# A change to a kernel

A Trainium2 kernel in Tile for eight cores. Each change is traced through the code before it is run; then its result is given, and at the end why.

## The inputs

From the reference program:

~~~python
D_MODEL = 2048
BATCH = 1
SEQ = 256
DEPTH = 2
N_MIXERS = 2
CONV_WIDTH = 31
SSM_GROUP = 16
SSM_GROUPS = D_MODEL // SSM_GROUP
SSM_STATE = 64
D_FF = 4 * D_MODEL
N_CONV_LAYERS = (DEPTH + 1) // 2
N_SSM_LAYERS = DEPTH // 2
EPS = 1e-6
DT_MIN = 1e-3
DT_MAX = 1e-1
kernel_name = "interleaved_conformer_conv_s5_hybrid"
~~~

The reference program's inputs, by name, type and shape, before any split over the cores:

~~~text
x: bfloat16 [1, 256, 2048]
mix_norm: bfloat16 [2, 2048]
conv_w_in: bfloat16 [1, 2048, 4096]
conv_b_in: bfloat16 [1, 4096]
conv_dw: bfloat16 [1, 31, 2048]
conv_dw_b: bfloat16 [1, 2048]
conv_ln_g: bfloat16 [1, 2048]
conv_ln_b: bfloat16 [1, 2048]
conv_w_out: bfloat16 [1, 2048, 2048]
conv_b_out: bfloat16 [1, 2048]
ssm_lambda_re: bfloat16 [1, 128, 64]
ssm_lambda_im: bfloat16 [1, 128, 64]
ssm_log_dt: bfloat16 [1, 128]
ssm_b_re: bfloat16 [1, 128, 64, 16]
ssm_b_im: bfloat16 [1, 128, 64, 16]
ssm_c_re: bfloat16 [1, 128, 16, 64]
ssm_c_im: bfloat16 [1, 128, 16, 64]
ssm_d: bfloat16 [1, 2048]
ssm_w_glu: bfloat16 [1, 2048, 4096]
mlp_norm: bfloat16 [2, 2048]
mlp_w_up: bfloat16 [2, 2048, 8192]
mlp_w_down: bfloat16 [2, 8192, 2048]
final_norm: bfloat16 [2048]
~~~

## The kernel

This version passes the check below.

~~~python
import math
import ml_dtypes
import numpy as np
from concourse import bass, mybir
F32 = mybir.dt.float32
BF = mybir.dt.bfloat16
A = mybir.AluOpType
AF = mybir.ActivationFunctionType
D = 2048
EPS = 1e-6
CORES = ("core_a", "core_b", "hbm")
G8 = [list(range(8))]
TAPS = 31
MAGIC = 12582912.0
TWO_PI = 2.0 * math.pi
def input_shard_spec():
    return {
        "conv_dw": (None, None, CORES),
        "conv_dw_b": (None, CORES),
        "conv_ln_g": (None, CORES),
        "conv_ln_b": (None, CORES),
        "conv_b_out": (None, CORES),
        "conv_w_out": (None, None, CORES),
        "mlp_norm": (None, CORES),
        "final_norm": (CORES,),
        "ssm_lambda_re": (None, CORES, None),
        "ssm_lambda_im": (None, CORES, None),
        "ssm_log_dt": (None, CORES),
        "ssm_b_re": (None, CORES, None, None),
        "ssm_b_im": (None, CORES, None, None),
        "ssm_c_re": (None, CORES, None, None),
        "ssm_c_im": (None, CORES, None, None),
        "ssm_d": (None, CORES),
        "mlp_w_up": (None, None, CORES),
        "mlp_w_down": (None, CORES, None),
    }
def const_table():
    p = np.arange(128)
    cols = {}
    parts = []
    at = 0
    def add(name, arr):
        nonlocal at
        cols[name] = (at, at + arr.shape[1])
        parts.append(arr.astype(np.float32))
        at += arr.shape[1]
    add("ident", np.eye(128))
    add("tokmask", (p[:, None] % 8 == np.arange(8)[None, :]))
    add("chunk", (p[:, None] // 8 == np.arange(16)[None, :]))
    add("tau", np.broadcast_to(np.concatenate([np.arange(9), np.arange(7, -1, -1)]), (128, 17)))
    add("n32", np.broadcast_to(np.arange(32), (128, 32)))
    add("eye16", (p[:, None] == np.arange(16)[None, :]))
    z = np.zeros((128, 1136))
    z[p, 112 + 128 * (p // 16) + p % 16] = 1.0
    return (np.concatenate(parts, 1).astype(ml_dtypes.bfloat16), cols, z.astype(ml_dtypes.bfloat16))
class Side:
    def __init__(self, gen, first=0, stride=1):
        self.gen, self.left, self.stride, self.done = gen, first, stride, False
    def step(self):
        if self.done:
            return
        if self.left > 0:
            self.left -= 1
            return
        v = next(self.gen, StopIteration)
        if v is StopIteration:
            self.done = True
        else:
            self.left = (self.stride if v is None else v) - 1
    def rest(self):
        run(self.gen)
        self.done = True
def weave(main, *sides, steps=10 ** 9):
    sides = [x if isinstance(x, Side) else Side(*x) for x in sides]
    for _ in range(steps):
        for x in sides:
            x.step()
        if next(main, StopIteration) is StopIteration:
            return
def run(g, n=10 ** 9):
    for _ in range(n):
        if next(g, StopIteration) is StopIteration:
            return
def kernel(tc, ins, outs):
    from contextlib import ExitStack
    with ExitStack() as es:
        es.enter_context(tc.manual_schedule())
        body(es, tc, ins, outs)
def body(es, tc, ins, outs):
    nc = tc.nc
    out = outs[0]
    V, S, P, T = nc.vector, nc.scalar, nc.gpsimd, nc.tensor
    ctab, ccols, etab = const_table()
    cdram = nc.inline_tensor(ctab, name="ctab")
    edram = nc.inline_tensor(etab, name="etab")
    ncol = ctab.shape[1]
    per = es.enter_context(tc.sbuf_pool(name="per", bufs=1))
    wp = es.enter_context(tc.sbuf_pool(name="wts", bufs=40))
    tmp = es.enter_context(tc.sbuf_pool(name="tmp", bufs=2))
    t1p = es.enter_context(tc.sbuf_pool(name="t1p", bufs=5))
    ps = es.enter_context(tc.psum_pool(name="ps", bufs=4))
    pss = es.enter_context(tc.psum_pool(name="pss", bufs=4))
    bufA = [per.tile([128, 8, 256], BF, name=f"bufA{h}") for h in range(2)]
    bufB = [per.tile([128, 8, 256], BF, name=f"bufB{h}") for h in range(2)]
    stLN = [per.tile([128, 256], F32, name=f"stLN{h}") for h in range(2)]
    stat = [[per.tile([128, 128], F32, name=f"stat{q}_{h}") for h in range(2)] for q in range(2)] * 2
    xt = [per.tile([128, D], BF, name=f"xt{h}", tag=f"xt{h}") for h in range(2)]
    nc.sync.dma_start(out=xt[0][:], in_=ins["x"][0, 0:128, :])
    cst = per.tile([128, ncol], BF, name="cst")
    S.dma_start(out=cst[:], in_=cdram[:, :])
    C = {k: cst[:, a:b] for k, (a, b) in ccols.items()}
    prA = per.tile([16, 128], BF, name="prA")
    S.dma_start(out=prA[:], in_=ins["mix_norm"][0, :].rearrange("(t p) -> t p", p=128))
    prB = per.tile([66, 128], BF, name="prB")
    S.dma_start(out=prB[4:66, :], in_=ins["conv_dw"][0].rearrange("k (t p) -> (k t) p", p=128))
    prC = per.tile([12, 128], BF, name="prC")
    prD = per.tile([20, 128], BF, name="prD")
    pid_pl = nc.gpsimd.partition_id()
    two = lambda ap: ap.rearrange("(t p) -> t p", p=128)
    P.dma_start(out=prB[0:2, :], in_=two(ins["conv_b_in"][0, bass.ds(pid_pl * 256, 256)]))
    P.dma_start(out=prB[2:4, :], in_=two(ins["conv_b_in"][0, bass.ds(pid_pl * 256 + 2048, 256)]))
    for nm, r0 in (("conv_dw_b", 0), ("conv_ln_g", 2), ("conv_ln_b", 4), ("conv_b_out", 6), ("mlp_norm", 8)):
        P.dma_start(out=prC[r0:r0 + 2, :], in_=two(ins[nm][0, :]))
    P.dma_start(out=prC[10:12, :], in_=two(ins["mix_norm"][1, bass.ds(pid_pl * 256, 256)]))
    P.dma_start(out=prD[0:2, :], in_=two(ins["mlp_norm"][1, :]))
    P.dma_start(out=prD[2:4, :], in_=two(ins["final_norm"][:]))
    for r0, nm in ((4, "ssm_lambda_re"), (12, "ssm_lambda_im")):
        P.dma_start(out=prD[r0:r0 + 8, :].rearrange("g (q s) -> g q s", q=2),
                    in_=ins[nm][0].rearrange("(q g) s -> g q s", q=2))
    ldt8 = per.tile([8, 2], BF, name="ldt8")
    P.dma_start(out=ldt8[:], in_=ins["ssm_log_dt"][0, :].rearrange("(q g) -> g q", q=2))
    for h in range(2):
        P.memset(stLN[h][:], 0.0)
        for q in range(2):
            P.memset(stat[q][h][:], 0.0)
    pid_sp = nc.sync.partition_id()
    chain = []
    def paced(i):
        if len(chain) >= 3:
            tc.add_manual_dep(
                i.ins, chain[-3].ins.name,
                mybir.DependencyInfo(mybir.DependencyClass.Sync, mybir.DependencyReason.DATA),
                reason="pace")
        chain.append(i)
    def wload(name, shape, src):
        t = wp.tile(shape, BF, name=name, tag="wt")
        paced(nc.sync.dma_start(out=t[:], in_=src))
        return t
    def load_glu(w, nm, between=None):
        tiles = []
        for q in range(4):
            tiles.append([wload(f"{nm}{q}{s}", [128, 4, 256],
                                w[0, q * 512:(q + 1) * 512, bass.ds(pid_sp * 256 + 2048 * s, 256)].rearrange(
                                    "(k p) c -> p k c", p=128)) for s in range(2)])
            if q == 0 and between:
                between()
        return tiles
    def load_up(l, between=None):
        tiles = [[], []]
        for mh in range(2):
            for kk in range(8):
                if between:
                    between()
                tiles[mh].append(wload(
                    f"up{l}_{mh}_{kk}", [128, 2, 512],
                    ins["mlp_w_up"][l, kk * 256:(kk + 1) * 256, mh * 512:(mh + 1) * 512].rearrange(
                        "(k p) c -> p k c", p=128)))
        return tiles
    def load_dn(l, tiles, lo, hi):
        for i in range(lo, hi):
            k, c = divmod(i, 2)
            tiles.append(wload(f"dn{l}_{k}_{c}", [128, 1024],
                               ins["mlp_w_down"][l, k * 128:(k + 1) * 128, c * 1024:(c + 1) * 1024]))
        return tiles
    win = load_glu(ins["conv_w_in"], "win", lambda: nc.sync.dma_start(out=xt[1][:], in_=ins["x"][0, 128:256, :]))
    wout = [wload(f"wout{q}", [128, 4, 256],
                  ins["conv_w_out"][0, q * 512:(q + 1) * 512, :].rearrange("(k p) n -> p k n", p=128))
            for q in range(4)]
    xo = [per.tile([128, 256], BF, name=f"xo{h}") for h in range(2)]
    bre = per.tile([128, 8, 16], BF, name="bre")
    bim = per.tile([128, 8, 16], BF, name="bim")
    crow = per.tile([128, 2, 2, 64], BF, name="crow")
    dB = per.tile([16, 256], BF, name="dB")
    E = per.tile([128, 1136], BF, name="E")
    late = []
    for t_, nm in ((bre, "ssm_b_re"), (bim, "ssm_b_im")):
        for q in range(2):
            late.append((t_[64 * q:64 * q + 64], ins[nm][0, 8 * q:8 * q + 8].rearrange("g s c -> s g c")))
    for ri, nm in enumerate(("ssm_c_re", "ssm_c_im")):
        late.append((crow[:, ri], ins[nm][0].rearrange("(t g) c s -> (g c) t s", t=2)))
    for h in range(2):
        late.append((xo[h][:], ins["x"][0, h * 128:(h + 1) * 128, bass.ds(pid_sp * 256, 256)]))
    late.append((dB[:], ins["ssm_d"][0, :].partition_broadcast(16)))
    late.append((E[:], edram[:, :]))
    def small_load():
        if late:
            o_, i_ = late.pop(0)
            nc.sync.dma_start(out=o_, in_=i_)
    up0 = load_up(0, small_load)
    dn0 = load_dn(0, [], 0, 12)
    onesb = per.tile([128, 128], BF, name="onesb")
    V.memset(onesb[:], 1.0)
    ones = per.tile([128, 128], F32, name="ones")
    V.memset(ones[:], 1.0)
    nhalf = per.tile([128, 1], F32, name="nhalf")
    V.memset(nhalf[:], -0.5)
    magic = per.tile([128, 1], F32, name="magic")
    V.memset(magic[:], MAGIC)
    quart = per.tile([128, 1], F32, name="quart")
    V.memset(quart[:], 0.25)
    vp = per.tile([128, 2, 30 + 256], BF, name="vp")
    V.memset(vp[:, :, 0:30], 0.0)
    Qp = per.tile([128, 8, 2, 2, 144], BF, name="Qp")
    V.memset(Qp[:], 0.0)
    ident = C["ident"]
    identf = per.tile([128, 128], F32, name="identf")
    V.tensor_copy(identf[:], ident)
    def psm(shape, dt=F32):
        return pss.tile(shape, dt, tag="sm", name="sm")
    def big():
        return ps.tile([128, 4, 128], F32, tag="mm", name="mm")
    def flat(ap):
        return ap.rearrange("p t f -> p (t f)")
    def gather(dst, src):
        s = sems.pop(0)
        n = cc.remote_dma_broadcast_einops(dst, src, remote_sem=s, repeat="R p f -> S p R f")
        cc.wait_inc(s, n, acquire=[dst])
    def gather_rows(dst, src, f):
        s = sems.pop(0)
        n = cc.remote_dma_broadcast_einops(dst[0:8, 0:f], src, remote_sem=s, repeat="R p f -> S (R p) f")
        cc.wait_inc(s, n, acquire=[dst[0:8, 0:f]])
    def scatter(dst, src):
        s = sems.pop(0)
        n = cc.remote_dma_broadcast_einops(dst, src, remote_sem=s, rearrange="R p S f -> S p R f")
        cc.wait_inc(s, n, acquire=[dst])
    pA = psm([128, 16], BF)
    T.transpose(pA[:], prA[:], ident[0:16, 0:16])
    gA = per.tile([128, 16], F32, name="gA")
    V.tensor_copy(gA[:], pA[:])
    hT = [per.tile([128, 16, 128], BF, name=f"hT{h}", tag=f"hT{h}") for h in range(2)]
    rx = [per.tile([128, 128], F32, name=f"rx{h}") for h in range(2)]
    ssx = [per.tile([128, 2], F32, name=f"ssx{h}") for h in range(2)]
    def transposed(h):
        for q in range(4):
            pt = psm([128, 4, 128], BF)
            for k in range(4):
                T.transpose(pt[:, k], xt[h][:, (4 * q + k) * 128:(4 * q + k + 1) * 128], ident)
            if q % 2 == 0:
                V.tensor_tensor(hT[h][:, 4 * q:4 * q + 4], pt[:],
                                gA[:, 4 * q:4 * q + 4].unsqueeze(2).to_broadcast([128, 4, 128]), A.mult)
            else:
                for k in range(4):
                    S.mul(hT[h][:, 4 * q + k], pt[:, k], gA[:, 4 * q + k:4 * q + k + 1])
            yield
    def row_scale(h):
        junk = tmp.tile([128, D], BF, name="junk", tag="b4")
        ss = ssx[h]
        S.activation(junk[:], xt[h][:], AF.Square, accum_out=ss[:, 0:1])
        P.tensor_scalar(ss[:, 1:2], ss[:, 0:1], 1.0 / D, EPS, A.mult, A.add)
        P.tensor_tensor(ss[:, 1:2], ss[:, 1:2], nhalf[:], A.pow)
        yield
        dg = t1p.tile([128, 128], F32, name="dgr", tag="t05")
        S.mul(dg[:], identf[:], ss[:, 1:2])
        yield
        p_ = psm([128, 128])
        T.matmul(p_[:], ones[:], dg[:], start=True, stop=True)
        S.copy(rx[h][:], p_[:])
    run(transposed(0))
    pB = psm([128, 66], BF)
    T.transpose(pB[:], prB[:], ident[0:66, 0:66])
    pbT = per.tile([128, 66], F32, name="pbT")
    V.tensor_copy(pbT[:], pB[:])
    hb = per.tile([128, 2], F32, name="hb")
    V.tensor_scalar(hb[:], pbT[:, 2:4], 0.5, None, A.mult)
    rs0, rs1 = row_scale(0), row_scale(1)
    shared = [b[:] for b in bufA + bufB + stLN] + [stat[q][h][:] for q in range(2) for h in range(2)]
    cc = es.enter_context(tc.collective(replica_groups=G8, shared_outs=shared, sems=28))
    sems = list(cc.sems)
    diag = per.tile([128, 2, TAPS, 128], BF, name="diag")
    def diags():
        for i in range(2 * TAPS):
            t, k = divmod(i, TAPS)
            c = pbT[:, 4 + 2 * k + t:5 + 2 * k + t]
            if i % 8 == 5:
                S.mul(diag[:, t, k], ident, c)
            elif i % 8 == 7 and i < 50:
                P.tensor_scalar(diag[:, t, k], ident, c, None, A.mult)
            else:
                V.tensor_scalar(diag[:, t, k], ident, c, None, A.mult)
            if i % 4 == 3:
                yield
    dgen = diags()
    xoT = []
    pcT = per.tile([128, 32], F32, name="pcT")
    def late_params(part):
        src, n, at = ((prC, 12, 0), (prD, 20, 12))[part]
        pC = psm([128, n], BF)
        T.transpose(pC[:], src[:], ident[0:n, 0:n])
        V.tensor_copy(pcT[:, at:at + n], pC[:])
    def residual():
        for h in range(2):
            pt = psm([128, 2, 128], BF)
            for t in range(2):
                T.transpose(pt[:, t], xo[h][:, t * 128:(t + 1) * 128], ident)
            xT = per.tile([128, 2, 128], F32, name=f"xoT{h}")
            S.copy(xT[:], pt[:])
            xoT.append(xT)
    col = lambda r: pcT[:, r:r + 1]
    M = {}
    def prep_dt():
        ldr = per.tile([8, 2, 64], BF, name="ldr")
        P.tensor_copy(ldr[:], ldt8[:].unsqueeze(2).to_broadcast([8, 2, 64]))
        yield
        pl = psm([128, 8], BF)
        T.transpose(pl[:], ldr[:].rearrange("p q s -> p (q s)"), ident[0:8, 0:8])
        dt = per.tile([128, 8], F32, name="dt")
        S.activation(dt[:], pl[:], AF.Exp)
        M["dt"] = dt
    bc = lambda ap, n: ap.unsqueeze(2).to_broadcast([128, 8, n])
    cb = lambda nm, n: C[nm].unsqueeze(1).to_broadcast([128, 8, n])
    def prep_angles():
        lr, li, dt = pcT[:, 16:24], pcT[:, 24:32], M["dt"]
        rt = per.tile([128, 16, 8], F32, name="rt")
        r = lambda i: rt[:, i]
        Lm = per.tile([128, 8, 17], F32, name="Lm")
        P.tensor_tensor(r(0), lr, dt[:], A.mult)
        P.tensor_tensor(Lm[:], bc(r(0), 17), cb("tau", 17), A.mult)
        P.tensor_tensor(r(1), li, dt[:], A.mult)
        P.tensor_scalar(r(1), r(1), 1.0 / TWO_PI, None, A.mult)
        mg = magic[:].to_broadcast([128, 8])
        def wrap(x, scratch, m):
            P.tensor_tensor(scratch, x, m, A.add)
            P.tensor_tensor(scratch, scratch, m, A.subtract)
            P.tensor_tensor(x, x, scratch, A.subtract)
        wrap(r(1), r(2), mg)
        P.tensor_scalar(r(3), r(1), 8.0, None, A.mult)
        wrap(r(3), r(2), mg)
        M["rt"], M["Lm"] = rt, Lm
        mgn = magic[:].unsqueeze(2).to_broadcast([128, 8, 17])
        qn = quart[:].unsqueeze(2).to_broadcast([128, 8, 17])
        sc = t1p.tile([128, 8, 17], F32, name="sctau", tag="t1k")
        ang = per.tile([128, 2, 8, 17], F32, name="angtau")
        P.tensor_tensor(ang[:, 0], bc(r(1), 17), cb("tau", 17), A.mult)
        wrap(ang[:, 0], sc[:], mgn)
        P.tensor_tensor(ang[:, 1], ang[:, 0], qn, A.add)
        wrap(ang[:, 1], sc[:], mgn)
        M["L"] = ang
    def prep_turns():
        sc = t1p.tile([128, 8, 32], F32, name="scn32", tag="t1k")
        rot = per.tile([128, 2, 8, 32], F32, name="rot")
        def wrap(x):
            V.tensor_scalar(sc[:], x, MAGIC, None, A.add)
            V.tensor_scalar(sc[:], sc[:], MAGIC, None, A.subtract)
            V.tensor_tensor(x, x, sc[:], A.subtract)
        V.tensor_tensor(rot[:, 0], bc(M["rt"][:, 3], 32), cb("n32", 32), A.mult)
        wrap(rot[:, 0])
        yield
        V.tensor_scalar(rot[:, 1], rot[:, 0], 0.25, None, A.add)
        wrap(rot[:, 1])
        yield
        S.activation(rot[:], rot[:], AF.Sin, scale=TWO_PI)
        yield
        snq = per.tile([128, 2, 8, 32], F32, name="snq")
        V.tensor_scalar(snq[:, 0], rot[:, 0], -1.0, None, A.mult)
        V.tensor_copy(snq[:, 1], rot[:, 0])
        M.update(rot=rot, snq=snq)
    def prep_funcs():
        Lm = M["Lm"]
        S.activation(Lm[:], Lm[:], AF.Exp)
        one = tmp.tile([1, 1], F32, name="one")
        S.activation(one[:], nhalf[0:1, :], AF.Silu)
        S.activation(M["L"][:], M["L"][:], AF.Sin, scale=TWO_PI)
    def prep_factors():
        rt, Lm, L = M["rt"], M["Lm"], M["L"]
        lr, li = pcT[:, 16:24], pcT[:, 24:32]
        r = lambda i: rt[:, i]
        Ls, Lc = L[:, 0], L[:, 1]
        V.tensor_tensor(Lc, Lc, Lm[:], A.mult)
        V.tensor_tensor(Ls, Ls, Lm[:], A.mult)
        V.tensor_tensor(r(6), lr, lr, A.mult)
        V.tensor_tensor(r(7), li, li, A.mult)
        V.tensor_scalar(r(4), Lc[:, :, 1], -1.0, None, A.add)
        V.tensor_copy(r(5), Ls[:, :, 1])
        V.tensor_tensor(r(6), r(6), r(7), A.add)
        V.tensor_tensor(r(8), r(4), lr, A.mult)
        V.tensor_tensor(r(9), r(5), li, A.mult)
        V.reciprocal(r(6), r(6))
        V.tensor_tensor(r(10), r(5), lr, A.mult)
        V.tensor_tensor(r(11), r(4), li, A.mult)
        V.tensor_tensor(r(8), r(8), r(9), A.add)
        V.tensor_tensor(r(10), r(10), r(11), A.subtract)
        V.tensor_tensor(r(8), r(8), r(6), A.mult)
        V.tensor_tensor(r(10), r(10), r(6), A.mult)
        kre, kim = r(8), r(10)
        yield
        Bf = per.tile([128, 2, 8, 16], F32, name="Bf")
        t1 = t1p.tile([128, 8, 16], F32, name="bt1", tag="t05")
        t2 = t1p.tile([128, 8, 16], F32, name="bt2", tag="t05")
        P.tensor_tensor(Bf[:, 0], bre[:], bc(kre, 16), A.mult)
        P.tensor_tensor(t1[:], bim[:], bc(kim, 16), A.mult)
        P.tensor_tensor(Bf[:, 1], bim[:], bc(kre, 16), A.mult)
        P.tensor_tensor(t2[:], bre[:], bc(kim, 16), A.mult)
        P.tensor_tensor(Bf[:, 0], Bf[:, 0], t1[:], A.subtract)
        P.tensor_tensor(Bf[:, 1], Bf[:, 1], t2[:], A.add)
        Bb = per.tile([128, 2, 8, 16], BF, name="Bb")
        S.copy(Bb[:], Bf[:])
        W = tmp.tile([128, 8, 2, 8, 16], BF, name="W", tag="b4")
        M.update(Bf=Bf, Bb=Bb, Lc=Lc, Ls=Ls, W=W)
        yield
        m8 = per.tile([128, 8], F32, name="m8")
        V.tensor_copy(m8[:], Lm[:, :, 8])
        dec = per.tile([128, 2, 8, 16], F32, name="dec")
        V.tensor_copy(dec[:, 0], bc(m8[:], 16))
        V.memset(dec[:, 0, :, 0:1], 0.0)
        V.tensor_copy(dec[:, 1], dec[:, 0])
        sp = per.tile([128, 2, 8, 32], BF, name="sp")
        V.memset(sp[:, :, :, 0:1], 0.0)
        sel = per.tile([128, 8, 16], F32, name="sel")
        V.tensor_copy(sel[:], C["tokmask"].unsqueeze(2).to_broadcast([128, 8, 16]))
        M.update(m8=m8, dec=dec, sp=sp, sel=sel)
    def prep_c():
        pc = psm([128, 2, 128], BF)
        for ri in range(2):
            T.transpose(pc[:, ri], crow[:, ri].rearrange("p q s -> p (q s)"), ident)
        Cf = per.tile([128, 2, 8, 16], F32, name="Cf")
        S.copy(Cf[:].rearrange("p r g c -> p r (g c)"), pc[:])
        M["Cf"] = Cf
    def prep_zero():
        GTs = []
        for i in range(2):
            t_ = per.tile([128, 4, 2, 2, 128], BF, name=f"GT{i}", tag=f"xt{i}")
            V.memset(t_[:], 0.0)
            GTs.append(t_)
            yield
        MT = per.tile([128, 2, 8, 128], BF, name="MT", tag="hT0")
        V.memset(MT[:], 0.0)
        M.update(GT=lambda g: GTs[g // 4][:, g % 4], MT=MT)
    def prep_mul():
        Bf, Cf, Lc, Ls, W = (M[k] for k in ("Bf", "Cf", "Lc", "Ls", "W"))
        for gh in range(2):
            gs = slice(4 * gh, 4 * gh + 4)
            br = lambda ri: Bf[:, ri, gs].unsqueeze(2).to_broadcast([128, 4, 8, 16])
            lw = lambda t_: t_[:, gs, 9:17].unsqueeze(3).to_broadcast([128, 4, 8, 16])
            w = [t1p.tile([128, 4, 8, 16], BF, name=f"w{i}", tag="tv") for i in range(4)]
            V.tensor_tensor(w[0][:], br(0), lw(Lc), A.mult)
            V.tensor_tensor(w[1][:], br(1), lw(Ls), A.mult)
            yield
            V.tensor_tensor(w[2][:], br(1), lw(Lc), A.mult)
            V.tensor_tensor(w[3][:], br(0), lw(Ls), A.mult)
            yield
            V.tensor_tensor(W[:, gs, 0], w[0][:], w[1][:], A.subtract)
            V.tensor_tensor(W[:, gs, 1], w[2][:], w[3][:], A.add)
            yield
        for gh in range(2):
            gs = slice(4 * gh, 4 * gh + 4)
            cr = lambda ri: Cf[:, ri, gs].unsqueeze(2).to_broadcast([128, 4, 9, 16])
            lq = lambda t_: t_[:, gs, 0:9].unsqueeze(3).to_broadcast([128, 4, 9, 16])
            u = [t1p.tile([128, 4, 9, 16], BF, name=f"u{i}", tag="tv") for i in range(4)]
            P.tensor_tensor(u[0][:], cr(0), lq(Lc), A.mult)
            V.tensor_tensor(u[1][:], cr(1), lq(Ls), A.mult)
            yield
            P.tensor_tensor(u[2][:], cr(0), lq(Ls), A.mult)
            V.tensor_tensor(u[3][:], cr(1), lq(Lc), A.mult)
            yield
            fl3 = lambda ap: ap.rearrange("p g t c -> p g (t c)")
            for gp in range(2):
                pr = slice(64 * gp, 64 * gp + 64)
                V.tensor_tensor(Qp[pr, gs, gp, 0, :], fl3(u[0][pr]), fl3(u[1][pr]), A.subtract)
                V.scalar_tensor_tensor(Qp[pr, gs, gp, 1, :], fl3(u[2][pr]), -1.0, fl3(u[3][pr]), A.mult, A.subtract)
                yield
    def prep_turn():
        GT, W = M["GT"], M["W"]
        for g in range(8):
            pw = psm([128, 2, 128], BF)
            for ri in range(2):
                T.transpose(pw[:, ri], W[:, g, ri].rearrange("p i c -> p (i c)"), ident)
            S.copy(GT(g)[:, 0, :, 0:64], pw[:, :, 0:64])
            S.copy(GT(g)[:, 1, :, 64:128], pw[:, :, 64:128])
            yield
    def prep_kernel():
        MT, Bb = M["MT"], M["Bb"]
        KT = per.tile([16, 2, 8, 128], BF, name="KT", tag="hT1")
        dd = t1p.tile([16, 16, 16], F32, name="dd", tag="t1k")
        V.tensor_tensor(dd[:], dB[:].rearrange("p (g c) -> p g c", c=16),
                        C["eye16"][0:16].unsqueeze(1).to_broadcast([16, 16, 16]), A.mult)
        for q in range(2):
            for t in range(2):
                pk = psm([16, 4, 128])
                for gg in range(4):
                    g = 4 * q + gg
                    for ri in range(2):
                        T.matmul(pk[:, gg], Bb[:, ri, g], Qp[:, g, t, ri, 0:128], start=(ri == 0), stop=(ri == 1))
                V.tensor_tensor(KT[:, t, 4 * q:4 * q + 4, 0:16], pk[:, :, 0:16],
                                dd[:, 8 * t + 4 * q:8 * t + 4 * q + 4], A.add)
                S.copy(KT[:, t, 4 * q:4 * q + 4, 16:128], pk[:, :, 16:128])
                yield
        for i in range(8):
            (P if i % 2 else S).dma_start(out=MT[16 * i:16 * i + 16, :, :, 16 * i:128], in_=KT[:, :, :, 0:128 - 16 * i])
    def send_ssq(xx, q, h):
        sq = tmp.tile([128, 2, 128], BF, name="sq")
        V.tensor_tensor(sq[:], xx[:], xx[:], A.mult)
        yield
        p_ = psm([128, 128])
        for t in range(2):
            T.matmul(p_[:], onesb[:], sq[:, t], start=(t == 0), stop=(t == 1))
        row = tmp.tile([1, 128], F32, name="row")
        S.copy(row[:], p_[0:1, :])
        gather_rows(stat[q][h], row[:], 128)
    r2s = {}
    def bcast_r2(q, h):
        p_ = psm([128, 128])
        T.matmul(p_[:], ones[:], stat[q][h][:], start=True, stop=True)
        r2 = t1p.tile([128, 128], F32, name="r2", tag="t05")
        V.tensor_scalar(r2[:], p_[:], 1.0 / D, EPS, A.mult, A.add)
        V.reciprocal(r2[:], r2[:])
        r2s[q, h] = r2
    def tok_r(q, h):
        p_ = psm([128, 1])
        T.matmul(p_[:], stat[q][h][:], ones[:, 0:1], start=True, stop=True)
        r = tmp.tile([128, 1], F32, name="rtok")
        V.tensor_scalar(r[:], p_[:], 1.0 / D, EPS, A.mult, A.add)
        P.tensor_tensor(r[:], r[:], nhalf[:], A.pow)
        return r
    def glu_mm(box, tiles, rhs):
        p_ = big()
        box.append(p_)
        for k in range(16):
            for m in range(4):
                w = tiles[k // 4][m // 2][:, k % 4, (m % 2) * 128:(m % 2) * 128 + 128]
                T.matmul(p_[:, m], w, rhs(k), start=(k == 0 and m == 0), stop=(k == 15 and m == 3))
            yield
    def conv_in(h):
        box = []
        yield from glu_mm(box, win, lambda k: hT[h][:, k])
        run(rs0 if h == 0 else rs1)
        p_ = box[0]
        rb = lambda: rx[h][:].unsqueeze(1).to_broadcast([128, 2, 128])
        sg = t1p.tile([128, 2, 128], F32, name="sg", tag="t1k")
        av = t1p.tile([128, 2, 128], F32, name="av", tag="t1k")
        V.tensor_tensor(sg[:], p_[:, 2:4], rb(), A.mult)
        for t in range(2):
            S.activation(sg[:, t], sg[:, t], AF.Tanh, bias=hb[:, t:t + 1], scale=0.5)
        if h == 0:
            run(rs1, 1)
        V.tensor_tensor(av[:], p_[:, 0:2], rb(), A.mult)
        for t in range(2):
            V.tensor_scalar(sg[:, t], sg[:, t], 0.5, 0.5, A.mult, A.add)
            V.scalar_tensor_tensor(vp[:, t, 30 + 128 * h:30 + 128 * h + 128], av[:, t], pbT[:, t:t + 1],
                                   sg[:, t], A.add, A.mult)
    vc = {}
    def conv(h):
        vv = per.tile([128, 2, 128], F32, name=f"vc{h}")
        vb = t1p.tile([128, 2, 2, 128], BF, name="vb", tag="t1k")
        vc[h] = (vv, vb)
        for t in range(2):
            p_ = psm([128, 128])
            for k in range(TAPS):
                T.matmul(p_[:], diag[:, t, k], vp[:, t, 128 * h + k:128 * h + k + 128],
                         start=(k == 0), stop=(k == TAPS - 1))
                if k % 4 == 3:
                    yield
            S.activation(vv[:, t], p_[:], AF.Identity, bias=col(t))
            S.activation(vb[:, 0, t], p_[:], AF.Identity, bias=col(t))
            V.tensor_tensor(vb[:, 1, t], vv[:, t], vv[:, t], A.mult)
            yield
    def ln_silu(h):
        vv, vb = vc[h]
        q_ = psm([128, 2, 128])
        for a in range(2):
            for t in range(2):
                T.matmul(q_[:, a], onesb[:], vb[:, a, t], start=(t == 0), stop=(t == 1))
        row = tmp.tile([1, 256], F32, name="rowln")
        if h == 0:
            S.copy(row[:], flat(q_[0:1]))
        else:
            V.tensor_copy(row[:], flat(q_[0:1]))
        gather_rows(stLN[h], row[:], 256)
        yield
        p_ = psm([128, 2])
        for a in range(2):
            T.matmul(p_[:, a:a + 1], stLN[h][:, 128 * a:128 * a + 128], ones[:, 0:1], start=True, stop=True)
        st = tmp.tile([128, 6], F32, name="lnst")
        V.tensor_scalar(st[:, 0:2], p_[:], 1.0 / D, None, A.mult)
        V.tensor_tensor(st[:, 2:3], st[:, 0:1], st[:, 0:1], A.mult)
        V.scalar_tensor_tensor(st[:, 3:4], st[:, 1:2], EPS, st[:, 2:3], A.add, A.subtract)
        V.tensor_scalar(st[:, 3:4], st[:, 3:4], EPS, None, A.max)
        P.tensor_tensor(st[:, 4:5], st[:, 3:4], nhalf[:], A.pow)
        dg = t1p.tile([128, 2, 128], F32, name="dgx", tag="t1k")
        V.scalar_tensor_tensor(st[:, 5:6], st[:, 0:1], -1.0, st[:, 4:5], A.mult, A.mult)
        S.mul(dg[:, 0], identf[:], st[:, 4:5])
        V.tensor_scalar(dg[:, 1], identf[:], st[:, 5:6], None, A.mult)
        yield
        b_ = psm([128, 2, 128])
        T.matmul(flat(b_[:]), ones[:], flat(dg[:]), start=True, stop=True)
        z = t1p.tile([128, 2, 128], F32, name="z", tag="t1k")
        b2 = lambda ap: ap.unsqueeze(1).to_broadcast([128, 2, 128])
        V.tensor_tensor(z[:], vv[:], b2(b_[:, 0]), A.mult)
        for t in range(2):
            V.tensor_tensor(z[:, t], z[:, t], b_[:, 1], A.add)
        sv = t1p.tile([128, 2, 128], BF, name="sv", tag="tb05")
        for t in range(2):
            S.activation(sv[:, t], z[:, t], AF.Silu, bias=col(4 + t), scale=col(2 + t))
        gather(bufA[h][:], flat(sv[:]))
    xr = {}
    def send_x(xx, prow, dst):
        xg = t1p.tile([128, 2, 128], BF, name="xg", tag="tb05")
        S.mul(xg[:, 0], xx[:, 0], col(prow))
        V.tensor_scalar(xg[:, 1], xx[:, 1], col(prow + 1), None, A.mult)
        gather(dst, flat(xg[:]))
    def w_out(h):
        p_ = psm([128, 2, 128])
        for m in range(2):
            for k in range(16):
                T.matmul(p_[:, m], wout[k // 4][:, k % 4, m * 128:(m + 1) * 128],
                         bufA[h][:, k // 2, (k % 2) * 128:(k % 2) * 128 + 128],
                         start=(k == 0), stop=(k == 15))
                if k % 4 == 3:
                    yield
        xx = per.tile([128, 2, 128], F32, name=f"x_{h}")
        for t in range(2):
            V.scalar_tensor_tensor(xx[:, t], p_[:, t], col(6 + t), xoT[h][:, t], A.add, A.add)
        xr[h] = xx
        send_x(xx, 8, bufB[h][:])
    act = {}
    def up(tiles, src, h):
        a_ = per.tile([128, 8, 128], BF, name=f"act_{h}")
        act[h] = a_
        for mh in range(2):
            pb = big()
            for k in range(16):
                for m in range(4):
                    T.matmul(pb[:, m], tiles[mh][k // 2][:, k % 2, m * 128:(m + 1) * 128],
                             src[:, k // 2, (k % 2) * 128:(k % 2) * 128 + 128],
                             start=(k == 0 and m == 0), stop=(k == 15 and m == 3))
                if k == 15:
                    rl = tmp.tile([128, 4, 128], BF, name="rl")
                    for c in range(2):
                        S.activation(rl[:, 2 * c:2 * c + 2], pb[:, 2 * c:2 * c + 2], AF.Relu)
                        V.tensor_tensor(a_[:, 4 * mh + 2 * c:4 * mh + 2 * c + 2], rl[:, 2 * c:2 * c + 2],
                                        rl[:, 2 * c:2 * c + 2], A.mult)
                yield
    def down(tiles, h, dst):
        for j in range(2):
            pb = [big(), big()]
            for k in range(8):
                for hf in range(2):
                    for s in range(4 * hf, 4 * hf + 4):
                        T.matmul(pb[hf][:, s % 4],
                                 tiles[2 * k + hf][:, (2 * (s % 4) + j) * 128:(2 * (s % 4) + j + 1) * 128],
                                 act[h][:, k], start=(k == 0 and s % 4 == 0), stop=(k == 7 and s % 4 == 3))
                    if (k, hf) == (7, 1):
                        sd = tmp.tile([128, 8, 128], BF, name="snd")
                        S.copy(sd[:, 0:4], pb[0][:])
                        V.tensor_copy(sd[:, 4:8], pb[1][:])
                        scatter(dst[:, :, j * 128:(j + 1) * 128], sd[:])
                    yield
    def reduced(h, src, q, gap=4):
        xx = xr[h]
        r2 = r2s[q, h]
        for j in range(2):
            p_ = psm([128, 128])
            for s in range(8):
                T.matmul(p_[:], ident, src[:, s, j * 128:(j + 1) * 128], start=(s == 0), stop=(s == 7))
            y = t1p.tile([128, 128], F32, name="rs", tag="t05")
            V.tensor_tensor(y[:], p_[:], r2[:], A.mult)
            V.tensor_tensor(xx[:, j], xx[:, j], y[:], A.add)
            if j == 0:
                yield gap
    wst = {}
    def ssm(h):
        yield from reduced(h, bufA[h], 0)
        xx = xr[h]
        xg = t1p.tile([128, 2, 128], BF, name="xgs", tag="tb05")
        S.mul(xg[:, 0], xx[:, 0], col(10))
        V.tensor_scalar(xg[:, 1], xx[:, 1], col(11), None, A.mult)
        for _ in send_ssq(xx, 1, h):
            yield 5
        pu = psm([128, 2, 8, 16])
        xj = xg[:].rearrange("p t (n j) -> p t j n", j=8)
        for g in range(8):
            for j in range(8):
                T.matmul(pu[:, :, g], E[:, 128 * g + 112 - 16 * j:128 * g + 240 - 16 * j], xj[:, :, j],
                         start=(g == 0 and j == 0), stop=(g == 7 and j == 7))
        yield 2
        r = tok_r(1, h)
        rc = tmp.tile([128, 16], F32, name="rc")
        V.tensor_scalar(rc[:], C["chunk"], r[:], None, A.mult)
        yield 5
        pr = psm([128, 16])
        T.matmul(pr[:], M["sel"][:].rearrange("p j c -> p (j c)"), rc[:], start=True, stop=True)
        rb = tmp.tile([128, 16], F32, name="rb")
        S.copy(rb[:], pr[:])
        U = t1p.tile([128, 2, 8, 16], BF, name="U", tag="tb05")
        V.tensor_tensor(U[:].rearrange("p t g n -> p (t g) n"), pu[:].rearrange("p t g n -> p (t g) n"),
                        rb[:].unsqueeze(1).to_broadcast([128, 16, 16]), A.mult)
        yield 4
        GT, MT = M["GT"], M["MT"]
        pv = psm([128, 2, 8, 16])
        for g in range(8):
            for ri in range(2):
                for t in range(2):
                    T.matmul(pv[:, ri, g], GT(g)[:, t, ri], U[:, t, g], start=(t == 0), stop=(t == 1))
        py = psm([128, 2, 8, 16])
        for t in range(2):
            for g in range(8):
                T.matmul(py[:, t, g], MT[:, t, g], U[:, t, g], start=(t == 0 and g == 0), stop=False)
        ns = slice(16 * h, 16 * h + 16)
        rot, snq, m8, sp = M["rot"], M["snq"], M["m8"], M["sp"]
        f3 = lambda ap: ap.rearrange("p r g n -> p (r g) n")
        t1 = t1p.tile([128, 2, 8, 16], F32, name="t1", tag="t1k")
        t2 = t1p.tile([128, 2, 8, 16], F32, name="t2", tag="t1k")
        for ri in range(2):
            V.tensor_tensor(t1[:, ri], pv[:, ri], rot[:, 1, :, ns], A.mult)
        V.tensor_tensor(f3(t2[:]), f3(pv[:]), f3(snq[:])[:, :, ns], A.mult)
        V.tensor_tensor(t1[:, 0], t1[:, 0], t2[:, 1], A.add)
        V.tensor_tensor(t1[:, 1], t1[:, 1], t2[:, 0], A.add)
        if h == 1:
            V.tensor_tensor(t1[:, :, :, 0], t1[:, :, :, 0], wst["carry"][:], A.add)
        w = per.tile([128, 2, 8, 16], F32, name="w")
        fl = lambda ap: ap.rearrange("p r g n -> p (r g n)")
        V.tensor_tensor_scan(fl(w[:]), fl(M["dec"][:]), fl(t1[:]), 0.0, A.mult, A.add)
        hi = 16 if h == 0 else 15
        t3 = t1p.tile([128, 2, 8, 16], F32, name="t1", tag="t1k")
        t4 = t1p.tile([128, 2, 8, 16], F32, name="t2", tag="t1k")
        for ri in range(2):
            V.tensor_tensor(t3[:, ri], w[:, ri], rot[:, 1, :, ns], A.mult)
        V.tensor_tensor(f3(t4[:]), f3(w[:]), f3(snq[:])[:, :, ns], A.mult)
        o = 16 * h + 1
        V.tensor_tensor(sp[:, 0, :, o:o + hi], t3[:, 0, :, 0:hi], t4[:, 1, :, 0:hi], A.subtract)
        V.tensor_tensor(sp[:, 1, :, o:o + hi], t3[:, 1, :, 0:hi], t4[:, 0, :, 0:hi], A.subtract)
        if h == 0:
            cr = per.tile([128, 2, 8], F32, name="carry")
            V.tensor_tensor(cr[:], w[:, :, :, 15], m8[:].unsqueeze(1).to_broadcast([128, 2, 8]), A.mult)
            wst["carry"] = cr
        yield 12
        for t in range(2):
            for g in range(8):
                for ri in range(2):
                    T.matmul(py[:, t, g], Qp[:, g, t, ri, 16:144], sp[:, ri, g, ns],
                             start=False, stop=(t == 1 and g == 7 and ri == 1))
        Y = t1p.tile([128, 2, 8, 16], BF, name="Y", tag="tb05")
        S.copy(Y[:], py[:])
        yield 2
        po = psm([128, 2, 16, 8])
        for j in range(8):
            for g in range(8):
                T.matmul(po[:, :, :, j], E[:, 128 * j + 112 - 16 * g:128 * j + 240 - 16 * g], Y[:, :, g],
                         start=(g == 0 and j == 0), stop=(g == 7 and j == 7))
        yb = t1p.tile([128, 2, 128], BF, name="yb", tag="tb05")
        S.activation(yb[:], po[:].rearrange("p t n j -> p t (n j)"), AF.Gelu_apprx_tanh)
        gather(bufB[h][:], flat(yb[:]))
    def glu_out(h):
        box = []
        yield from glu_mm(box, wglu, lambda k: bufB[h][:, k // 2, (k % 2) * 128:(k % 2) * 128 + 128])
        p_ = box[0]
        sg = t1p.tile([128, 2, 128], F32, name="sg", tag="t1k")
        S.activation(sg[:], p_[:, 2:4], AF.Tanh, scale=0.5)
        V.scalar_tensor_tensor(xr[h][:], p_[:, 0:2], 0.5, xr[h][:], A.mult, A.add)
        V.scalar_tensor_tensor(sg[:], sg[:], 0.5, p_[:, 0:2], A.mult, A.mult)
        V.tensor_tensor(xr[h][:], xr[h][:], sg[:], A.add)
        send_x(xr[h], 12, bufA[h][:])
    def final(h):
        yield from reduced(h, bufB[h], 2)
        xx = xr[h]
        xf = t1p.tile([128, 2, 128], BF, name="xf", tag="tb05")
        S.mul(xf[:, 0], xx[:, 0], col(14))
        V.tensor_scalar(xf[:, 1], xx[:, 1], col(15), None, A.mult)
        sg = send_ssq(xx, 3, h)
        next(sg)
        yield 5
        pt = psm([128, 2, 128], BF)
        for t in range(2):
            T.transpose(pt[:, t], xf[:, t], ident)
        xk = t1p.tile([128, 256], BF, name="xfk", tag="tb05")
        S.copy(xk[:], flat(pt[:]))
        run(sg)
        gather(bufA[h][:], xk[:])
        yield 14
        r = tok_r(3, h)
        o = tmp.tile([128, D], BF, name="xn", tag="b4")
        for c in range(2):
            V.tensor_scalar(o[:, c * 1024:(c + 1) * 1024],
                            bufA[h][:, 4 * c:4 * c + 4].rearrange("p r f -> p (r f)"), r[:], None, A.mult)
            (nc.sync if c == 0 else nc.scalar).dma_start(
                out=out[0, h * 128:(h + 1) * 128, c * 1024:(c + 1) * 1024], in_=o[:, c * 1024:(c + 1) * 1024])
    def params():
        late_params(0)
        yield
        late_params(1)
        yield
    pdt, pfac, pz, prt = prep_dt(), prep_factors(), prep_zero(), prep_turns()
    tr1, lp = transposed(1), params()
    run(dgen, 2)
    run(rs0, 1)
    run(pdt, 1)
    weave(conv_in(0), (tr1, 4, 2), (dgen, 1, 3), (lp, 7, 4), (rs0, 13, 100))
    run(tr1)
    weave(conv_in(1), (dgen, 0, 1), (pdt, 2, 100), (rs1, 10, 100))
    run(dgen)
    prep_angles()
    load_dn(0, dn0, 12, 16)
    run(conv(0))
    ln0, ln1 = ln_silu(0), ln_silu(1)
    def middle():
        residual()
        yield
        prep_c()
        yield
    mid = middle()
    weave(conv(1), (ln0, 4, 100), (mid, 8, 3))
    run(ln0, 1)
    run(ln1, 1)
    prep_funcs()
    run(ln0)
    run(ln1, 1)
    run(pfac, 1)
    run(ln1)
    run(w_out(0))
    sq0 = send_ssq(xr[0], 0, 0)
    run(sq0, 1)
    run(pfac, 1)
    w1 = w_out(1)
    run(w1, 2)
    run(sq0)
    run(w1)
    wglu = load_glu(ins["ssm_w_glu"], "wglu")
    sq1 = send_ssq(xr[1], 0, 1)
    run(sq1, 1)
    pm = prep_mul()
    run(pm, 1)
    def r2step(q, h):
        bcast_r2(q, h)
        yield
    def zeros():
        run(pz)
        yield
    ptn, pk = prep_turn(), prep_kernel()
    sm, st, sk = Side(pm, 1, 3), Side(ptn, 26, 4), Side(pk, 18, 3)
    weave(up(up0, bufB[0], 0), (sq1, 3, 100), sm, (zeros(), 8, 100), (r2step(0, 0), 24, 100), st)
    weave(down(dn0, 0, bufA[0]), sm, (pfac, 8, 100), (prt, 14, 4), st, (r2step(0, 1), 4, 100), sk)
    sm.rest()
    st.rest()
    run(prt)
    c0, c1 = Side(ssm(0), 2), Side(ssm(1), 2)
    weave(up(up0, bufB[1], 1), sk, c0)
    sk.rest()
    up1 = load_up(1)
    d1 = down(dn0, 1, bufA[1])
    weave(d1, c0, steps=16)
    c0.rest()
    weave(d1, steps=6)
    run(glu_out(0))
    sq = send_ssq(xr[0], 2, 0)
    run(sq, 1)
    weave(d1, (sq, 3, 100))
    dn1 = load_dn(1, [], 0, 16)
    weave(up(up1, bufA[0], 0), c1, (r2step(2, 0), 20, 100))
    d1 = down(dn1, 0, bufB[0])
    weave(d1, c1, steps=22)
    c1.rest()
    run(glu_out(1))
    sq = send_ssq(xr[1], 2, 1)
    run(sq, 1)
    weave(d1, (sq, 3, 100))
    f0, f1 = Side(final(0), 2), final(1)
    weave(up(up1, bufA[1], 1), f0, (r2step(2, 1), 20, 100))
    weave(down(dn1, 1, bufB[1]), f0)
    f0.rest()
    run(f1)
~~~

## The check

Each version is built for the chip and then run in the instruction-level simulator with its race detector on. The run must end, and the outputs must be finite and agree with the reference within bounds. A version can fail by a data race, a semaphore race, a deadlock, NaN or inf, wrong values, a read of memory that it has not written, or a refusal by the build. The simulator fills memory that was never written with NaN and refuses most reads of bytes that still belong to an earlier tile. Tile gives a tile its slot at its first write; tiles of one tag take their slots in the order in which the code first writes them, while other ready work may be reordered; a deadlock over slots is found when the kernel is built.

## Change 1, to the kernel above

~~~diff
--- before.py
+++ after.py
@@ -283,7 +283,7 @@
             c = pbT[:, 4 + 2 * k + t:5 + 2 * k + t]
             if i % 8 == 5:
                 S.mul(diag[:, t, k], ident, c)
-            elif i % 8 == 7 and i < 50:
+            elif i % 8 == 7 and i < 30:
                 P.tensor_scalar(diag[:, t, k], ident, c, None, A.mult)
             else:
                 V.tensor_scalar(diag[:, t, k], ident, c, None, A.mult)
@@ -336,6 +336,7 @@
         P.tensor_scalar(r(3), r(1), 8.0, None, A.mult)
         wrap(r(3), r(2), mg)
         M["rt"], M["Lm"] = rt, Lm
+        yield
         mgn = magic[:].unsqueeze(2).to_broadcast([128, 8, 17])
         qn = quart[:].unsqueeze(2).to_broadcast([128, 8, 17])
         sc = t1p.tile([128, 8, 17], F32, name="sctau", tag="t1k")
@@ -396,12 +397,12 @@
         Bf = per.tile([128, 2, 8, 16], F32, name="Bf")
         t1 = t1p.tile([128, 8, 16], F32, name="bt1", tag="t05")
         t2 = t1p.tile([128, 8, 16], F32, name="bt2", tag="t05")
-        P.tensor_tensor(Bf[:, 0], bre[:], bc(kre, 16), A.mult)
-        P.tensor_tensor(t1[:], bim[:], bc(kim, 16), A.mult)
-        P.tensor_tensor(Bf[:, 1], bim[:], bc(kre, 16), A.mult)
-        P.tensor_tensor(t2[:], bre[:], bc(kim, 16), A.mult)
-        P.tensor_tensor(Bf[:, 0], Bf[:, 0], t1[:], A.subtract)
-        P.tensor_tensor(Bf[:, 1], Bf[:, 1], t2[:], A.add)
+        V.tensor_tensor(Bf[:, 0], bre[:], bc(kre, 16), A.mult)
+        V.tensor_tensor(t1[:], bim[:], bc(kim, 16), A.mult)
+        V.tensor_tensor(Bf[:, 1], bim[:], bc(kre, 16), A.mult)
+        V.tensor_tensor(t2[:], bre[:], bc(kim, 16), A.mult)
+        V.tensor_tensor(Bf[:, 0], Bf[:, 0], t1[:], A.subtract)
+        V.tensor_tensor(Bf[:, 1], Bf[:, 1], t2[:], A.add)
         Bb = per.tile([128, 2, 8, 16], BF, name="Bb")
         S.copy(Bb[:], Bf[:])
         W = tmp.tile([128, 8, 2, 8, 16], BF, name="W", tag="b4")
@@ -495,7 +496,7 @@
                 S.copy(KT[:, t, 4 * q:4 * q + 4, 16:128], pk[:, :, 16:128])
                 yield
         for i in range(8):
-            (P if i % 2 else S).dma_start(out=MT[16 * i:16 * i + 16, :, :, 16 * i:128], in_=KT[:, :, :, 0:128 - 16 * i])
+            nc.sync.dma_start(out=MT[16 * i:16 * i + 16, :, :, 16 * i:128], in_=KT[:, :, :, 0:128 - 16 * i])
     def send_ssq(xx, q, h):
         sq = tmp.tile([128, 2, 128], BF, name="sq")
         V.tensor_tensor(sq[:], xx[:], xx[:], A.mult)
@@ -571,32 +572,24 @@
                 T.matmul(q_[:, a], onesb[:], vb[:, a, t], start=(t == 0), stop=(t == 1))
         row = tmp.tile([1, 256], F32, name="rowln")
         if h == 0:
-            S.copy(row[:], flat(q_[0:1]))
+            S.mul(row[:], flat(q_[0:1]), 1.0 / D)
         else:
-            V.tensor_copy(row[:], flat(q_[0:1]))
+            V.tensor_scalar(row[:], flat(q_[0:1]), 1.0 / D, None, A.mult)
         gather_rows(stLN[h], row[:], 256)
         yield
-        p_ = psm([128, 2])
-        for a in range(2):
-            T.matmul(p_[:, a:a + 1], stLN[h][:, 128 * a:128 * a + 128], ones[:, 0:1], start=True, stop=True)
-        st = tmp.tile([128, 6], F32, name="lnst")
-        V.tensor_scalar(st[:, 0:2], p_[:], 1.0 / D, None, A.mult)
-        V.tensor_tensor(st[:, 2:3], st[:, 0:1], st[:, 0:1], A.mult)
-        V.scalar_tensor_tensor(st[:, 3:4], st[:, 1:2], EPS, st[:, 2:3], A.add, A.subtract)
-        V.tensor_scalar(st[:, 3:4], st[:, 3:4], EPS, None, A.max)
-        P.tensor_tensor(st[:, 4:5], st[:, 3:4], nhalf[:], A.pow)
-        dg = t1p.tile([128, 2, 128], F32, name="dgx", tag="t1k")
-        V.scalar_tensor_tensor(st[:, 5:6], st[:, 0:1], -1.0, st[:, 4:5], A.mult, A.mult)
-        S.mul(dg[:, 0], identf[:], st[:, 4:5])
-        V.tensor_scalar(dg[:, 1], identf[:], st[:, 5:6], None, A.mult)
-        yield
-        b_ = psm([128, 2, 128])
-        T.matmul(flat(b_[:]), ones[:], flat(dg[:]), start=True, stop=True)
+        p_ = psm([128, 2, 128])
+        T.matmul(flat(p_[:]), ones[:], stLN[h][:], start=True, stop=True)
+        b2 = lambda ap: ap.unsqueeze(1).to_broadcast([128, 2, 128])
+        m2 = t1p.tile([128, 128], F32, name="m2", tag="t05")
+        S.activation(m2[:], p_[:, 0], AF.Square)
         z = t1p.tile([128, 2, 128], F32, name="z", tag="t1k")
-        b2 = lambda ap: ap.unsqueeze(1).to_broadcast([128, 2, 128])
-        V.tensor_tensor(z[:], vv[:], b2(b_[:, 0]), A.mult)
-        for t in range(2):
-            V.tensor_tensor(z[:, t], z[:, t], b_[:, 1], A.add)
+        V.tensor_tensor(z[:], vv[:], b2(p_[:, 0]), A.subtract)
+        var = t1p.tile([128, 128], F32, name="var", tag="t05")
+        V.scalar_tensor_tensor(var[:], p_[:, 1], EPS, m2[:], A.add, A.subtract)
+        P.tensor_scalar(var[:], var[:], EPS, -0.5, A.max, A.pow)
+        yield
+        for t in range(2):
+            V.tensor_tensor(z[:, t], z[:, t], var[:], A.mult)
         sv = t1p.tile([128, 2, 128], BF, name="sv", tag="tb05")
         for t in range(2):
             S.activation(sv[:, t], z[:, t], AF.Silu, bias=col(4 + t), scale=col(2 + t))
@@ -654,7 +647,7 @@
                         V.tensor_copy(sd[:, 4:8], pb[1][:])
                         scatter(dst[:, :, j * 128:(j + 1) * 128], sd[:])
                     yield
-    def reduced(h, src, q, gap=4):
+    def reduced(h, src, q, gap=10):
         xx = xr[h]
         r2 = r2s[q, h]
         for j in range(2):
@@ -789,17 +782,21 @@
         late_params(1)
         yield
     pdt, pfac, pz, prt = prep_dt(), prep_factors(), prep_zero(), prep_turns()
+    pan, pm = prep_angles(), None
     tr1, lp = transposed(1), params()
     run(dgen, 2)
     run(rs0, 1)
     run(pdt, 1)
-    weave(conv_in(0), (tr1, 4, 2), (dgen, 1, 3), (lp, 7, 4), (rs0, 13, 100))
+    weave(conv_in(0), (tr1, 4, 2), (dgen, 1, 3), (lp, 7, 4), (pdt, 13, 100), (rs0, 13, 100), (pan, 14, 100))
     run(tr1)
-    weave(conv_in(1), (dgen, 0, 1), (pdt, 2, 100), (rs1, 10, 100))
+    weave(conv_in(1), (dgen, 0, 1), (rs1, 10, 100))
     run(dgen)
-    prep_angles()
+    run(pan)
     load_dn(0, dn0, 12, 16)
-    run(conv(0))
+    def once(f, *a):
+        f(*a)
+        yield
+    weave(conv(0), (once(prep_funcs), 8, 100), (pz, 9, 100))
     ln0, ln1 = ln_silu(0), ln_silu(1)
     def middle():
         residual()
@@ -807,18 +804,21 @@
         prep_c()
         yield
     mid = middle()
-    weave(conv(1), (ln0, 4, 100), (mid, 8, 3))
+    weave(conv(1), (pfac, 0, 100), (ln0, 4, 100), (mid, 8, 3))
     run(ln0, 1)
     run(ln1, 1)
-    prep_funcs()
     run(ln0)
+    run(pfac, 1)
+    pm = prep_mul()
     run(ln1, 1)
-    run(pfac, 1)
+    run(pm, 2)
     run(ln1)
+    run(pm, 1)
+    run(pz)
     run(w_out(0))
     sq0 = send_ssq(xr[0], 0, 0)
     run(sq0, 1)
-    run(pfac, 1)
+    run(pm, 2)
     w1 = w_out(1)
     run(w1, 2)
     run(sq0)
@@ -826,18 +826,10 @@
     wglu = load_glu(ins["ssm_w_glu"], "wglu")
     sq1 = send_ssq(xr[1], 0, 1)
     run(sq1, 1)
-    pm = prep_mul()
-    run(pm, 1)
-    def r2step(q, h):
-        bcast_r2(q, h)
-        yield
-    def zeros():
-        run(pz)
-        yield
     ptn, pk = prep_turn(), prep_kernel()
-    sm, st, sk = Side(pm, 1, 3), Side(ptn, 26, 4), Side(pk, 18, 3)
-    weave(up(up0, bufB[0], 0), (sq1, 3, 100), sm, (zeros(), 8, 100), (r2step(0, 0), 24, 100), st)
-    weave(down(dn0, 0, bufA[0]), sm, (pfac, 8, 100), (prt, 14, 4), st, (r2step(0, 1), 4, 100), sk)
+    sm, st, sk = Side(pm, 1, 4), Side(ptn, 10, 4), Side(pk, 10, 3)
+    weave(up(up0, bufB[0], 0), (sq1, 3, 100), (prt, 3, 7), sm, (once(bcast_r2, 0, 0), 24, 100), st)
+    weave(down(dn0, 0, bufA[0]), sm, (pfac, 4, 100), st, (once(bcast_r2, 0, 1), 14, 100), sk)
     sm.rest()
     st.rest()
     run(prt)
@@ -854,7 +846,7 @@
     run(sq, 1)
     weave(d1, (sq, 3, 100))
     dn1 = load_dn(1, [], 0, 16)
-    weave(up(up1, bufA[0], 0), c1, (r2step(2, 0), 20, 100))
+    weave(up(up1, bufA[0], 0), c1, (once(bcast_r2, 2, 0), 24, 100))
     d1 = down(dn1, 0, bufB[0])
     weave(d1, c1, steps=22)
     c1.rest()
@@ -863,7 +855,7 @@
     run(sq, 1)
     weave(d1, (sq, 3, 100))
     f0, f1 = Side(final(0), 2), final(1)
-    weave(up(up1, bufA[1], 1), f0, (r2step(2, 1), 20, 100))
+    weave(up(up1, bufA[1], 1), f0, (once(bcast_r2, 2, 1), 20, 100))
     weave(down(dn1, 1, bufB[1]), f0)
     f0.rest()
     run(f1)
~~~

### Trace

1. Hunks, in order.
- `diags`: the Pool branch limit goes from 50 to 30; writes `diag`.
- `prep_angles`: a `yield` after `M["rt"], M["Lm"]`; it becomes a generator.
- `prep_factors`: six ops on `Bf`, `bt1`, `bt2` (tag t05) go from P to V.
- `prep_kernel`: eight DMAs KT to MT go from P/S queues to sync.
- `ln_silu`: row scaled by 1/D; broadcast matmul into `p_` [128,2,128]; `m2`, `var` (t05), `z` (t1k); `lnst`, `dgx` and one PSUM tile go.
- `reduced`: gap 4 to 10.
- Driver: `pan`, `once`, moved `pdt`, `prep_funcs`, `pz`, `pfac`, `pm`, `prt`, new Side counts; `r2step` replaced by `once(bcast_r2, ...)`.

2. `diags`. `i % 8 == 7` gives 7, 15, 23 to P and 31, 39, 47 now to the V branch; i=55 was on V before. Every i from 0 to 61 still takes exactly one branch. `ident` is bf16 SBUF and `c` is a [128,1] column of `pbT`, the same operands as V's other taps. All 62 taps are written before `conv(0)` by `run(dgen)`.

3. `weave(conv_in(0), ...)`. `conv_in` yields 16 times, so the iterations are 0..16. `lp` (7, 4) runs `late_params(0)` at 7 and `late_params(1)` at 11. `pdt` runs its second part at 13 and sets `M["dt"]`. `pan` starts at 14. Does it read `pcT[:, 16:32]` before those columns are written? `late_params(1)` wrote columns 12..31 at 11, with prD rows 4..11 landing at 16..23 and rows 12..19 at 24..31. `M["dt"]` exists since 13. The first part of `pan` sets `rt` and `Lm`; the second, in `run(pan)`, writes `ang`, and `wrap`, `r` and `lr` survive the yield as generator locals. Removing `pdt` from the `conv_in(1)` weave loses nothing.

4. `weave(conv(0), (once(prep_funcs), 8, 100), (pz, 9, 100))`. Conv yields 7+1 per t, 16 in all, so 8 and 9 are reached. `prep_funcs` reads `M["Lm"]` and `M["L"]`, both set by the end of `run(pan)`. `pz` takes one part: GT0 in tag xt0. Does it take bytes still read? `xt[0]` is read by `transposed(0)` and `rs0`, both finished. The shapes match: 4·2·2·128·2 = 4096 bytes, as `[128, 2048]` bf16. Later `run(pz)` takes xt1 and hT0; `tr1`, `rs1` and both `conv_in` have been emitted. `M["GT"]` and `M["MT"]` are set there, before `ptn` or `pk` is stepped.

5. `pfac` at iteration 0 of conv(1): reads `Lc`, `Ls`, `Lm` after Exp and Sin were emitted in conv(0). It writes rt rows 4..11; `prt` reads row 3, which is left alone. Part two, `run(pfac, 1)` after `run(ln0)`, sets Bf, Bb, Lc, Ls, W. The V ops read `bre`/`bim`, loaded by `small_load` (10 entries, 16 calls). Both inputs start at partition 0, so the quadrant hang the Trainium skill describes is not in play.

6. `prep_mul`: its first `next` reads M for Bf, Cf, Lc, Ls, W. Is Cf there? `mid` at 8 runs `residual`, at 11 `prep_c`; conv(1) has 17 iterations, so yes. W and Bf come from `pfac` part two, emitted before `run(pm, 2)`.

7. The serious suspicion: can `prep_turn` read W, or `prep_kernel` read Qp (zeros from the memset), too early? `pm` has 14 yielding parts: 1-3 W for gh0, 4-6 W for gh1, 7-10 Qp gh0, 11-14 Qp gh1. Before `up`: 2+1+2 = 5 parts. `up` yields 32 times, iterations 0..32. `Side(pm, 1, 4)` runs part 6 at 1, then 7 at 5, 8 at 9, 9 at 13, 10 at 17, 11 at 21, 12 at 25, 13 at 29. After 29 `left` is 3; 30, 31 and 32 bring it to 0, so part 14 runs at iteration 0 of `down`. `ptn` starts at 10, after part 6 completed W. `sk` first appears in `down`; its first part is at 10 there, after part 14. It ends at 22 with the DMAs. Both reads follow their writers.

8. `tv` has five slots. The w set for gh1 starts after part 3 read all four of gh0; the u set starts after part 6. At most four are live in code order, so no slot waits on later code.

9. Other sides. `prt` (3, 7) runs at 3, 10, 17, 24 and sets `rot` and `snq`; `scn32` holds one of five t1k slots meanwhile. `pfac` at 4 in `down` writes m8, dec, sp, sel before `c0` runs. `bcast_r2(0,0)` at 24 follows the wholly run `sq0`; `(0,1)` at 14 of `down` follows `sq1`, finished at 3 of `up`; `(2,0)` at 24 and `(2,1)` at 20 both lie under 33 and precede the `final` that reads them.

10. Sync-queue DMAs. KT rows come from V and S at parts 1-4; the MT memset is in `run(pz)`. The eight targets are partitions 16i..16i+15. Could sync wait on something behind itself? The weights queued earlier need slots of `win` and `wout`, last read by `conv_in` and `w_out(1)`; `load_up(1)` comes after the MT copies. KT depends on pm, dB and the matmuls, none of which needs a later sync DMA. No cycle. As the Trainium skill states, queue order does not order DMAs, but Tile's dependencies on KT and MT tiles supply waits.

11. `ln_silu`. Eight rows of stLN carry sums over D; rows 8..127 are zero from the P memset. `ones.T @ stLN` gives on every partition mean at `p_[:,0]` and mean square at `p_[:,1]`, one per token on the free axis, matching `vv` [channel, t, token]. z = (x − mean)·(E+EPS−mean²)^−0.5, then scale and bias in Silu: the old formula. `max` with EPS precedes `pow`, so no NaN. N=256 fp32 is 1 KiB, one bank.

12. Operands: `z` and `var` each read one PSUM input, as the Trainium skill requires of VectorE. `P.tensor_scalar(var, ..., A.max, A.pow)` is SBUF only; P already runs two-op `tensor_scalar` and `pow` separately. Whether the pair is allowed as an immediate form has no printed prohibition; the operands are legal for Pool. `S` Square and V both read bank `p_`; can they collide? Tile's bank tracking serializes two engines on one bank.

13. Slots. t05 order is dgr0, dgr1, m2_0, var_0, bt1, bt2, m2_1, var_1, r2..., with readers emitted before any sixth live tile. t1k holds vb and z, at most three here. PSUM `sm`: `p_` dies within its part. SBUF use falls.

14. `gap=10`: `c0` runs at 2, 12, 17, 19, 24, 28, 40, 42; iterations 33 on are in `d1`, 16 steps, then `c0.rest()`. Gathers into bufB still follow scatters that other cores send only after their `up` reads. Semaphore pops keep one sequence on all cores, still within 28.

15. Every moved reader follows its writer. The riskiest new access is `prep_kernel` reading Qp; part 14 of `pm` at `down` iteration 0 against `Side(pk, 10, 3)` closes it. What remains open is the fused `max`/`pow` on Pool, with nothing against it. The forecast is a pass.

Verdict before the run: it passes the check (chance of passing: 86 in 100).

### Result

The version was refused by the build.

~~~text
AssertionError: tensor_scalar on nc.gpsimd: op0=max and op1=pow must each be one of bypass, add, subtract, mult, max, min, is_equal, is_gt, is_ge, is_le, is_lt, the Pool engine's TENSOR_SCALAR op set (neuron-cc: NCC_IXCG966 "Instruction engine check failed (Pool)"; a bit-vector op pair is a Vector-engine-only form there, NCC_IBIR766). not_equal and the bit-vector ops run on nc.vector.tensor_scalar; divide, pow, mod and abs_max on neither engine's tensor_scalar
~~~

## Trying a fix

Steps 12 and 15 of the trace left this open and forecast a pass. The message refuses a `tensor_scalar` on `nc.gpsimd` with op0=max and op1=pow. Only `P.tensor_scalar(var[:], var[:], EPS, -0.5, A.max, A.pow)` in `ln_silu`, a line of the change, has that pair. `max` is in the printed op set; `pow` is not, and the message says that neither engine's `tensor_scalar` takes it. The passing kernel never used that form: its powers were `P.tensor_tensor` with `nhalf` as exponent, as `row_scale` and `tok_r` still do. A repair has to supply the same floor at EPS and the same power in accepted forms: `P.tensor_scalar` with `A.max` alone, then `P.tensor_tensor` with `A.pow` and `nhalf` broadcast from [128,1] to [128,128]. Moving the line to V would meet the same refusal. No other printed `tensor_scalar` carries `A.pow`.

~~~diff
--- before.py
+++ after.py
@@ -587,5 +587,6 @@
         var = t1p.tile([128, 128], F32, name="var", tag="t05")
         V.scalar_tensor_tensor(var[:], p_[:, 1], EPS, m2[:], A.add, A.subtract)
-        P.tensor_scalar(var[:], var[:], EPS, -0.5, A.max, A.pow)
+        P.tensor_scalar(var[:], var[:], EPS, None, A.max)
+        P.tensor_tensor(var[:], var[:], nhalf[:].to_broadcast([128, 128]), A.pow)
         yield
         for t in range(2):
~~~

Both forms have printed precedents on Pool: a `tensor_scalar` with one op, `tensor_tensor` with `A.pow`, and `magic[:].to_broadcast([128, 8])` as an operand. `var` keeps its shape, slot and value, so no space total or order changes. The build stopped at this line, so what follows it is untested: the later `pfac` and `pz` steps, the `pm` steps, the KT to MT DMAs on sync, and slots of t05 and t1k. The trace's counts make these likely to hold. Chance of passing: 82 in 100.

The patched version passed the check.

The run confirms that the build accepts both split instructions and that the whole patched version passes the check; it was not run on a chip. The patch cures the fault and gives up only the fusion of `max` and `pow` in one Pool instruction. The other hunks passed together with it, so none is proven alone. The printed code shows no other place to mend.

## Why change 1 failed

The deciding rule comes from the build's message: an op has to be allowed in the instruction form that carries it, and on Pool `pow` is outside the `tensor_scalar` set. Before the change `ln_silu` kept to that rule by splitting the work: `max` in a `V.tensor_scalar`, then `pow` in a `P.tensor_tensor` whose exponent came from the tile `nhalf`.

On a chip. The build refuses this version, so no program exists and nothing reaches a chip.

The trace in hindsight. Step 12 went wrong. It reached the line and let it go with "Whether the pair is allowed as an immediate form has no printed prohibition; the operands are legal for Pool", closing on the absence of a rule. Its support, that P "already runs two-op `tensor_scalar` and `pow` separately", was the clue read backwards. In `row_scale` a P `tensor_scalar` with `A.mult, A.add` is followed by a separate `tensor_tensor` for `pow`; `tok_r` likewise splits it off after a V `tensor_scalar`. That split pointed to a limit, though the printed code does not state it. Step 15 repeated the opening and still forecast a pass.

Step 7's count of `pm` holds on a recount: 14 yields, five parts before `up`, part 6 at iteration 1 and part 14 at iteration 0 of `down`. Step 14's list of `c0` trips also follows from the yields. The refused build tested neither; the patched version keeps both schedules and passed.

To carry over. When a change fuses an op into another instruction form on an engine, look for that op in that form on that engine in the passing code. By the message, `pow` is refused in `tensor_scalar` on both Pool and the Vector engine, while on Pool a `tensor_tensor` with a tile of exponents builds.
